# A change to a kernel

A Trainium2 kernel in raw Bass. Each change is traced through the code before it is run; then its result is given, and at the end why.

## The inputs

From the reference program:

~~~python
D_MODEL = 1024
BATCH = 1
SEQ = 512
DEPTH = 2
CHUNK = 64
N_A_LAYERS = DEPTH // 2
N_B_LAYERS = DEPTH - N_A_LAYERS
RWKV_HEAD = 64
RWKV_HEADS = D_MODEL // RWKV_HEAD
DECAY_LORA = 64
A_LORA = 64
GATE_LORA = 160
LNX_EPS = 64e-5
DA_HEAD_DIM = 64
DA_HEADS = D_MODEL // (2 * DA_HEAD_DIM)
DA_V_DIM = 2 * DA_HEAD_DIM
ROPE_DIM = DA_HEAD_DIM // 4
ROPE_THETA = 500000.0
Q_BLOCK = 128
SUBLN_EPS = 1e-5
D_FF = ((8 * D_MODEL + 3 * 256 - 1) // (3 * 256)) * 256
NORM_EPS = 1e-6
MIX_WIDTH = D_MODEL
BRANCH = MIX_WIDTH // 2
GLA_HEADS = 4
GLA_DK = BRANCH // 2 // GLA_HEADS
GLA_DV = BRANCH // GLA_HEADS
GLA_RANK = 16
GLA_TAU = 16.0
GLA_CHUNK = 64
SGU_GROUPS = 4
SGU_CHUNK = 128
SGU_CH = BRANCH // SGU_GROUPS
RET_HEADS = 4
RET_DK = BRANCH // 2 // RET_HEADS
RET_DV = BRANCH // RET_HEADS
RET_CHUNK = 128
ROPE_BASE = 10000.0
POOL_WINDOWS = (2, 4, 8, 16)
POOL_CH = BRANCH // len(POOL_WINDOWS)
DN_ALPHA = (2 * DEPTH) ** 0.25
DN_BETA = (8 * DEPTH) ** -0.25
LN_EPS = 1e-5
def setup_inputs(seed=0):
    out = dict(first_inputs(seed))
    for name, value in second_inputs(seed + 1).items():
        if name != "x":
            out[name + "_2"] = value
    return out
def setup_inputs(seed=0):
    import zlib
    import numpy as np
    out = dict(_drawn_inputs(seed))
    spreads = {}
    factors = {'rw_w1': 3.249,
     'rw_w2': 3.244,
     'rw_lnx_w': 3.751,
     'kv_g': 3.315,
     'k_norm_g': 5.156,
     'da_q_norm_g': 4.976,
     'da_lam_q2': 3.169,
     'da_subln_g': 5.336,
     'l0_b_a_2': 8.0,
     'l0_gla_norm_g_2': 3.67,
     'l0_sgu_ln_g_2': 8.0,
     'l0_sgu_ln_b_2': 31.238,
     'l0_b_s_2': 3.28,
     'l1_ret_norm_g_2': 3.806,
     'l1_pool_scale_2': 8.0,
     'l1_ln_b_2': 2.806}
    for name, (base, spread) in spreads.items():
        noise = np.random.default_rng([zlib.crc32(name.encode()), seed]).standard_normal(out[name].shape)
        drawn = base * np.exp(spread * noise) if base else spread * noise
        out[name] = __import__('jax').numpy.asarray(drawn.astype(out[name].dtype))
    for name, factor in factors.items():
        out[name] = (out[name] * factor).astype(out[name].dtype)
    return out
~~~

## The kernel

This version passes the check below. Parts that the changes do not touch are left out, as marked.

~~~python
from contextlib import ExitStack
import numpy as np
import concourse.bass as bass
from concourse import mybir
F32 = mybir.dt.float32
F32R = mybir.dt.float32r
BF16 = mybir.dt.bfloat16
I32 = mybir.dt.int32
ALU = mybir.AluOpType
ACT = mybir.ActivationFunctionType
AX = mybir.AxisListType
P = 128
S = 512
# ... lines 14 to 187 left out
        self.before = {}
# ... lines 189 to 193 left out
        self.before[key] = [self.user[b] for b in banks if b in self.user]
# ... lines 195 to 279 left out
def core_slots(tt):
# ... lines 281 to 291 left out
    for name in ("start", "X0", "N0", "center", "U0", "T0", "SY0", "N1", "spread", "YS0", "scale", "T1", "bv", "bt", "yt",
                 "N2", "X1", "T2", "U1", "N3", "SY1", "T3", "YS1", "vb", "N4", "Ak", "T4", "Rb", "T5", "bonT", "AV", "Rk",
# ... lines 294 to 298 left out
        elif name in ("bv", "vb") and 1 <= tt <= TT:
            out += [(name, tt - 1)]
        elif name in ("center", "spread", "scale", "yt") and tt >= 2:
# ... lines 302 to 304 left out
        elif name in chain and 1 <= tt <= TT:
            out += chain[name]
        elif name in mine and t:
# ... lines 308 to 311 left out
def make_jobs():
# ... lines 313 to 327 left out
    for tt in range(TT + 2):
        for what, n, *lv in core_slots(tt):
# ... lines 330 to 343 left out
            elif what in ("AV", "kt", "bt", "vb"):
# ... lines 345 to 413 left out
        for what, i in EVEN_AT.get(n, ()):
# ... lines 415 to 440 left out
        for what, i in ODD_AT.get(n, ()):
# ... lines 442 to 477 left out
def build(nc, t, out):
    JB = make_jobs()
    ctx = ExitStack()
    with ctx:
# ... lines 482 to 496 left out
        def sem(name):
            return ctx.enter_context(nc.semaphore(name))
# ... lines 499 to 535 left out
        kf = a_("kf", [P, KT, S])
# ... lines 537 to 542 left out
        sgf = a_("sgf", [P, 2, S])
# ... lines 544 to 609 left out
        ev = a_("ev", [P, TT, S])
        ega = a_("ega", [P, 4, S])
        esv = a_("esv", [P, 4, S])
        egb = a_("egb", [P, 4, S])
        elr = a_("elr", [16, S])
        gw = a_("gw", [P, 4, S])
        svt = here(a_.spot[0])("svt", [P, 2, S])
        gcum = a_("gcum", [P, 2, S])
        gend = a_("gend", [P, 2, NCH])
        keep_e = a_("keep_e", [P, S])
        en_hi = a_("en_hi", [16, S], F32R)
        en_lo = a_("en_lo", [16, S], F32R)
        wa2 = a_("wa2", [16, 256])
        ws = a_("ws", [P, 4, P])
        wsT = a_("wsT", [P, 4, P])
        bsr = a_("bsr", [1, S])
        even_end = a_.spot[0]
        b_ = here((end - 5 * size([P, S], F32)) // 32 * 32)
        kt2 = b_("kt2", [P, 2, 256])
        posi = here(b_.spot[0])("posi", [P, S], I32)
        sT = b_("sT", [P, 2, S])
        est = [b_(f"est{i}", [P, 4, P]) for i in range(2)]
        assert even_end <= (end - 5 * size([P, S], F32)) // 32 * 32, (even_end - end) / 2048
        a_ = here(arena)
        omix = a_("omix", [P, KT, S])
        oqk = a_("oqk", [P, 4, S])
        ov = a_("ov", [P, TT, S])
        ogc = a_("ogc", [P, 4, S])
        ogd = a_("ogd", [P, 4, S])
        PAD = max(POOL_WINDOWS)
        opp = a_("opp", [P, 4, PAD + S])
        csn = here(a_.spot[0])("csn", [P, 2, S])
        psh = a_("psh", [P, 2, PAD + S])
        cret = a_("cret", [P, 4 * P + 2 * S])
        oqi = a_("oqi", [P, 2, S])
        orw = a_("orw", [P, 2, S])
        pool16 = a_("pool16", [P, 16])
        wpl = a_("wpl", [P, 4, P])
        on_hi = a_("on_hi", [16, S], F32R)
        on_lo = a_("on_lo", [16, S], F32R)
        assert a_.spot[0] <= (end - 5 * size([P, S], F32)) // 32 * 32, (a_.spot[0] - end) / 2048
        a_ = here(arena)
        ost = a_("ost", [P, TT, D])
        last_rows = a_("last_rows", [1, 2 * D])
        psum = ctx.enter_context(nc.psum_tensor("psum", [P, 8, S], F32))
        cst_in = sem("cst_in")
        rows_in = sem("rows_in")
        x_in = [sem(f"x_in{i}") for i in range(4)]
        heads_in = sem("heads_in")
        keep_in = sem("keep_in")
        lvl_in = sem("lvl_in")
        raw_full = [sem("raw_full0"), sem("raw_full1")]
        hi_ready = sem("hi_ready")
        lo_ready = sem("lo_ready")
        kstep = sem("kstep")
        step_a, step_d = sem("step_a"), sem("step_d")
        job_done = sem("job_done")
        job_a, job_d = sem("job_a"), sem("job_d")
        xf_ready = sem("xf_ready")
        xhi_ready, xlo_ready = sem("xhi_ready"), sem("xlo_ready")
        sq_ready, sq_used = sem("sq_ready"), sem("sq_used")
        heads_ready = sem("heads_ready")
        dve_seq = sem("dve_seq")
        act_seq = sem("act_seq")
        pool_seq = sem("pool_seq")
        mid_f, mid_h, mid_l = sem("mid_f"), sem("mid_h"), sem("mid_l")
        lora_in = [sem("lora_in0"), sem("lora_in1")]
        lora_hi, lora_lo = sem("lora_hi"), sem("lora_lo")
        ring_half, ring_mixed = sem("ring_half"), sem("ring_mixed")
        ring_xh, ring_xl, ring_used = sem("ring_xh"), sem("ring_xl"), sem("ring_used")
        h_ready, mix_half = sem("h_ready"), sem("mix_half")
        sq_k, sq_k_used = sem("sq_k"), sem("sq_k_used")
        w_sum, w_exp = sem("w_sum"), sem("w_exp")
        k_gain, k_grow, r_decay = sem("k_gain"), sem("k_grow"), sem("r_decay")
        key_d, bon_d, bon_pe = sem("key_d"), sem("bon_d"), sem("bon_pe")
        rt_ready = sem("rt_ready")
        ff_raw, ff_prod = sem("ff_raw"), sem("ff_prod")
        kn_f, kn_h, kn_l = sem("kn_f"), sem("kn_h"), sem("kn_l")
        zero_ready = sem("zero_ready")
        eye_ready, unit_ready = sem("eye_ready"), sem("unit_ready")
        sy_done = sem("sy_done")
        s_new = sem("s_new")
        sg_h, sg_l = sem("sg_h"), sem("sg_l")
        bv_ready, y_center, y_square, y_var = sem("bv_ready"), sem("y_center"), sem("y_square"), sem("y_var")
        y_root, y_norm, z_ready = sem("y_root"), sem("y_norm"), sem("z_ready")
        ff_gate, ff_hi, ff_lo = sem("ff_gate"), sem("ff_hi"), sem("ff_lo")
        out_sem = sem("out_sem")
        hn_a, hn_pe = sem("hn_a"), sem("hn_pe")
        rope_in, lam_in = sem("rope_in"), sem("lam_in")
        lam_row, lam_ready = sem("lam_row"), sem("lam_ready")
        sc_max = sem("sc_max")
        lsq_ready = sem("lsq_ready")
        half_done, half_out = sem("half_done"), sem("half_out")
        pc_ready = sem("pc_ready")
        hn_rot = sem("hn_rot")
        small_in = sem("small_in")
        gl_a, gl_d = sem("gl_a"), sem("gl_d")
        g_state = sem("g_state")
        pad_p = sem("pad_p")
        sv_ready = sem("sv_ready")
        gate_p = sem("gate_p")
        mix_a = sem("mix_a")
        ln_x, ln_shift, ln_sq, ln_var = sem("ln_x"), sem("ln_shift"), sem("ln_sq"), sem("ln_var")
        ln_root, ln_scale, ln_zd, ln_za = sem("ln_root"), sem("ln_scale"), sem("ln_zd"), sem("ln_za")
        ln_t, ln_out, rows_last = sem("ln_t"), sem("ln_out"), sem("rows_last")
        odd_in, pos_in = sem("odd_in"), sem("pos_in")
        ang_d, ang_a = sem("ang_d"), sem("ang_a")
        rot_done = sem("rot_done")
        r_state = sem("r_state")
        win_p, win_d = sem("win_p"), sem("win_d")
        omix_a = sem("omix_a")
        def bank(i, n=S):
            return psum[:, i, 0:n]
        def job_banks(key):
            return tuple(b % 8 for b in JB.info[key][0])
        def wait_done(eng, key):
            eng.wait_ge(job_done, JB.info[key][2] + 1)
        def wait_job(eng, key):
            _, who, _, n = JB.info[key]
            eng.wait_ge(job_a if who == "A" else job_d, n)
        def wait_step(eng, s):
            who, n = PL.taken[s]
            eng.wait_ge(step_a if who == "A" else step_d, n)
        def wait_product(eng, name):
            wait_step(eng, PL.first[name] + PL.count[name] - 1)
        def wait_banks(eng, key):
            for kind, what in JB.before[key]:
                if kind == "job":
                    wait_job(eng, what)
                else:
                    wait_step(eng, what)
        def step_banks(s):
            return step_pair(s)[:2]
        def pcol(name, i=0, rows=slice(0, P)):
            return pv[rows, PV[name] + i:PV[name] + i + 1]
        def c_(name, n=P, o=0):
            return cst[:, CST[name] + o:CST[name] + o + n]
        def wv(tile):
            return tile[:, :].rearrange("p (k c) -> p k c", k=8)
        def xready(v, k):
            return 8 * v + k + 1
        def xf_count(v, k):
            return 8 * (v - sum(1 for n in NO_XF if XV[n] < v)) + k + 1
        def halves(h):
            return slice(64 * h, 64 * h + 64)
        def blocks(ap):
            return ap.rearrange("p b (k c) -> p (b k) c", c=CH)
        def whole(tile):
            return tile[:, :, :, :].rearrange("p b k c -> p (b k) c")
        def mask(name, n=2 * KT):
            at_ = CORE_MASKS.index(name)
            return lvl[:, at_:at_ + 1, :].to_broadcast([P, n, CH])
        def tile_of(a, n):
            return a[:, :, P * n:P * n + P]
        def by_head(a, n):
            return tile_of(a, n).rearrange("p k (q c) -> p k q c", c=CH)
        def per_head(i):
            return xf[:, 0, CH + 16 * i:CH + 16 * i + 16].rearrange("p (k q) -> p k q", q=2)
        def along(a):
            return a[:, :, :, None].to_broadcast([P, KT, 2, CH])
        def unit_mask(name):
            return lvl[:, None, CORE_MASKS.index(name), None, :].to_broadcast([P, 2, 4, CH])
        def stacked(lv):
            return TN0 if lv == 0 else TN[(lv + 1) % 2]
        def split_k(ap, g):
            return ap.rearrange("p b (k c) -> p b k c", c=CH)[:, :, 4 * g:4 * g + 4, :]
        def square_buffer(i):
# ... lines 777 to 925 left out
            def link(ins):
                seq[0] += 1
                ins.then_inc(pool_seq, 1)
                pool.wait_ge(pool_seq, seq[0])
# ... lines 930 to 1012 left out
        def _(act):
            seq = [0]
            def link(ins):
                seq[0] += 1
                ins.then_inc(act_seq, 1)
                act.wait_ge(act_seq, seq[0])
# ... lines 1019 to 1082 left out
            def norm_squares(i, v=None, early=None):
                for k in range(KT):
# ... lines 1085 to 1092 left out
                    act.activation(square_buffer(i)[:, k % 2, :], x[:, k, :], ACT.Square).then_inc(sq_ready, 1)
# ... lines 1094 to 1117 left out
            def layer_norm(n):
# ... lines 1119 to 1123 left out
                for p in range(2):
                    k0, k1 = ((0, 6), (6, 8))[p]
                    for tt in range(TT):
# ... lines 1127 to 1131 left out
                        act.activation(junk[:, 2 * tt:2 * tt + 2, :] if p else junk[:, k0:k1, :],
                                       token_rows(tt, k0, k1), ACT.Square, bias=yshift[:, tt:tt + 1],
# ... lines 1134 to 1191 left out
            def keys_out(i):
                s = PL.first["k"] + i
                act.wait_ge(kstep, step_end(s))
                for m in range(2):
                    last = act.activation(kf[:, 2 * i + m, :], bank(step_banks(s)[m]), ACT.Copy)
                last.then_inc(step_a, 1)
            def key_tile(k):
                act.activation(sgf[:, k % 2, :], kf[:, k, :], ACT.Square, scale=pcol("rw_k_k", k)).then_inc(sq_k, 1)
# ... lines 1200 to 1243 left out
            act.activation(sgf[0:16, 0, :], psum[0:16, 4, :], ACT.Sqrt).then_inc(job_a, 1)
# ... lines 1245 to 1247 left out
            act.activation(kn_hi[:, :], sgf[0:16, 0, :], ACT.Copy).then_inc(kn_h, 1)
# ... lines 1249 to 1252 left out
            act.activation(sgf[:, 0, :], bank(b[0]), ACT.Sigmoid)
            act.activation(sgf[96:128, 1, :], psum[96:128, b[1], :], ACT.Sigmoid).then_inc(step_a, 1)
            for i in range(4):
                s = PL.first["v"] + i
                next_slot(s)
                act.wait_ge(kstep, step_end(s))
                b = step_banks(s)
                for m in range(2):
                    last = act.activation(vt[:, 2 * m:2 * m + 2, 256 * i:256 * i + 256],
                                          psum[:, b[m], :].rearrange("p (t c) -> p t c", t=2), ACT.Copy)
                last.then_inc(step_a, 1)
            act.activation(sg_hi[:, 0, :], sgf[:, 0, :], ACT.Copy)
            act.activation(sg_hi[96:128, 1, :], sgf[96:128, 1, :], ACT.Copy).then_inc(sg_h, 1)
            act.wait_ge(lo_ready, PL.first_slot["g2"] + 1)
            for h in range(2):
                at_ = CST["ident"] + CH * h
                ins = act.activation(TN0[halves(h), :, :, 0, :, :].rearrange("p g b k c -> p (g b) k c"),
                                     cst[halves(h), None, None, at_:at_ + CH].to_broadcast([CH, 4, 4, CH]), ACT.Copy)
            ins.then_inc(eye_ready, 1)
            for tt in range(TT + 2):
                for what, n, *lv in core_slots(tt):
                    if what == "B" and n == KT:
                        wait_done(act, ("bonus",))
                        act.activation(rt[0:16, :], psum[0:16, 5, :], ACT.Copy).then_inc(job_a, 1)
                    elif what == "T":
                        key = ("T", n, *lv)
                        wait_done(act, key)
                        b = job_banks(key)[0]
                        to = stacked(lv[0] + 1)[:, lv[1], :, :, :, :]
                        if lv[0] < NLV - 2:
                            act.activation(to.rearrange("p b t k c -> p (b t k) c"),
                                           blocks(psum[:, b:b + 2, :]), ACT.Copy).then_inc(job_a, 1)
                        else:
                            to = to[:, :, 0, :, :] if lv[0] < NLV - 1 else Ti[:, lv[1], :, :, :]
                            act.activation(to.rearrange("p b k c -> p b (k c)"),
                                           psum[:, b:b + 2, 0:4 * CH], ACT.Copy).then_inc(job_a, 1)
                    elif what in ("bt", "kt"):
                        key = (what, n)
                        wait_done(act, key)
                        b = job_banks(key)[0]
                        to, m = btok if what == "bt" else ktok, P if n < TT else CH
                        act.activation(to[0:m, :].rearrange("p (b c) -> p b c", b=2), psum[0:m, b:b + 2, :],
                                       ACT.Copy).then_inc(job_a, 1)
                    elif what == "AV":
                        key = ("AV", n)
                        wait_done(act, key)
                        if n:
                            wait_job(act, ("X", 2 * n - 1))
                        b = job_banks(key)[0]
                        act.activation(whole(AV), blocks(psum[:, b:b + 2, :]), ACT.Copy).then_inc(job_a, 1)
                    elif what == "U":
                        key = ("U", n)
                        wait_done(act, key)
                        h = halves(1 - n % 2)
                        act.activation(us[h, :, :, :].rearrange("p b k c -> p (b k) c"), blocks(psum[h, 6:8, :]),
                                       ACT.Copy).then_inc(job_a, 1)
                    elif what == "YS":
                        key, h = ("Y", n), halves(n % 2)
                        wait_done(act, key)
                        act.activation(kf[h, :, P * (n // 2):P * (n // 2) + P].rearrange("p k (q c) -> p q k c", q=2),
                                       psum[h, 6:8, :].rearrange("p q (k c) -> p q k c", c=CH),
                                       ACT.Copy).then_inc(job_a, 1)
                        if n == NCH - 1:
                            high(PL.first_slot["o"] + 1)
                    elif what == "G":
                        s = PL.first["g2"] + n
                        act.wait_ge(kstep, step_end(s))
                        for m in range(2):
                            last = act.activation(gate[:, 2 * n + m, :], bank(step_banks(s)[m]), ACT.Copy)
                        last.then_inc(step_a, 1)
                    elif what == "bonT":
                        key = ("bonT", 0)
                        wait_done(act, key)
                        act.activation(xf[:, 0, 0:CH], bank(job_banks(key)[0], CH), ACT.Copy).then_inc(job_a, 1)
                    elif what == "vb":
                        key = ("vb", n)
                        wait_done(act, key)
                        b = job_banks(key)[0]
                        for k in range(KT):
                            last = act.activation(rf[:, k, P * n:P * n + P],
# ... lines 1333 to 1342 stand in the diff
                                       scale=1.0 / HN).then_inc(y_root, 1)
                    if what == "bt" and n == TT:
                        high(PL.first_slot["o"])
            act.wait_ge(z_ready, TT)
            x_high(XV["y"], rf)
            for i in range(1, 4):
                high(PL.first_slot["o"] + 1 + i)
            norm_squares(1, XV["ffn0"], PL.first_slot["gu0"] + 1)
            ffn(0)
            act.wait_ge(lam_row, 1)
            wait_done(act, ("lam",))
            act.activation(col[:, 0:2], psum[:, 7, 0:2], ACT.Exp).then_inc(job_a, 1)
            norm_squares(2, XV["qin"], PL.first_slot["q"] + 1)
            rq, rk = xf[0:16, 1, :], xf[0:16, 0, :]
            def qk_part(n):
                for what, w, i in QK_AT.get(n, ()):
                    if what == "sq":
                        wait_step(act, PL.first["q" if w == "q" else "kk"] + i // 2)
                        if w == "k" and i == 0:
                            wait_done(act, ("hsq", "q", 0))
                        act.activation(oT[:, i, :], (aq if w == "q" else ak)[:, i, :], ACT.Square).then_inc(hn_a, 1)
                    elif what == "root":
                        key = ("hsq", w, i)
                        if w == "q":
                            act.wait_ge(xlo_ready, xready(XV["kvin"], KT - 1))
                        elif i:
                            act.wait_ge(kn_l, 1 + i)
                        wait_done(act, key)
                        act.activation(rq if w == "q" else rk, psum[0:16, job_banks(key)[0], :], ACT.Sqrt,
                                       bias=cst[0:16, C_EPS6:C_EPS6 + 1], scale=1.0 / HN).then_inc(job_a, 1)
                    elif what == "inv":
                        act.wait_ge(kn_f, 2 + i)
                        if i:
                            wait_done(act, ("hinv", 2 * i - 1))
                        act.activation(n_hi[:, :], rk, ACT.Copy).then_inc(kn_h, 1)
            for n in range(72):
                if n % 8 == 0 and n:
                    next_slot(PL.first["q"] + n // 8)
                if n == 24:
                    x_high(XV["kvin"])
                qk_part(n)
            wait_job(act, ("rtT",))
            def values_out(i, m):
                for r in range(2):
                    tt = 2 * m + r
                    ins = act.activation(av[:, tt, 256 * i:256 * i + 256],
                                         psum[:, step_banks(PL.first["kv"] + i)[m], 256 * r:256 * r + 256],
                                         ACT.Copy, scale=col[:, 24 + tt:25 + tt])
                return ins
            act.wait_ge(kstep, step_end(PL.first["kv"]))
            values_out(0, 0)
            values_out(0, 1).then_inc(step_a, 1)
            for p in range(N_UNITS + 2):
                j = p // PER_STEP
                if p % PER_STEP == 0 and 1 <= j <= WOVEN:
                    act.wait_ge(kstep, step_end(PL.first["kv"] + j))
                    values_out(j, 1).then_inc(step_a, 1)
                if p % PER_STEP == 0 and j < WOVEN:
                    next_slot(PL.first["kv"] + 1 + j)
                if p % PER_STEP == PER_STEP // 2 and j < WOVEN:
                    act.wait_ge(half_done, j + 1)
                    values_out(1 + j, 0).then_inc(half_out, 1)
                if p < N_UNITS:
                    hd, tq = unit(p)
                    b = job_banks(("sc", p))
                    act.wait_ge(sc_max, p + 1)
                    for sub in range(2):
                        q = 2 * (p % 3) + sub
                        ins = act.activation(Pb[:, q, 0:P * (tq + 1)], psum[:, b[sub], 0:P * (tq + 1)], ACT.Exp,
                                             bias=col[:, 4 + q:5 + q],
                                             scale=invq[:, tq, 2 * hd + sub:2 * hd + sub + 1],
                                             accum_out=(l1s[:, tq, hd:hd + 1] if sub == 0 else col[:, 16 + q:17 + q]))
                    ins.then_inc(job_a, 1)
                if p >= 2 and unit(p - 2)[1] == TT - 1:
                    hd = unit(p - 2)[0]
                    empty(("ot", hd), oT[:, hd, :])
                if 0 <= p - 1 < N_UNITS:
                    key = ("pt", p - 1)
                    wait_done(act, key)
                    n = P * (unit(p - 1)[1] + 1)
                    act.activation(PTs[:, (p - 1) % 2, 0:n], bank(job_banks(key)[0], n), ACT.Copy).then_inc(job_a, 1)
                if p >= 2 and unit(p - 2)[1] == TT - 1:
                    hd = unit(p - 2)[0]
                    wait_job(act, ("ot", hd))
                    act.activation(aq[:, hd, :], oT[:, hd, :], ACT.Square).then_inc(hn_a, 1)
# ... lines 1428 to 1463 left out
            def even_part(n):
                for what, i in EVEN_AT.get(n, ()):
# ... lines 1466 to 1476 left out
                    elif what == "sq":
# ... lines 1478 to 1481 left out
                        act.activation(xf[:, 0, :], mix[:, i, :], ACT.Square).then_inc(hn_a, 1)
# ... lines 1483 to 1485 left out
                        act.activation(xf[:, 1, :], esv[:, i, :], ACT.Square).then_inc(hn_a, 1)
# ... lines 1487 to 1514 left out
            def odd_part(n):
                for what, i in ODD_AT.get(n, ()):
# ... lines 1517 to 1521 left out
                    elif what == "sq":
# ... lines 1523 to 1525 left out
                        act.activation(xf[:, i % 2, :], omix[:, i, :], ACT.Square).then_inc(hn_a, 1)
# ... lines 1527 to 1543 left out
        def _(dve):
            seq = [0]
            def link(ins):
                seq[0] += 1
                ins.then_inc(dve_seq, 1)
                dve.wait_ge(dve_seq, seq[0])
# ... lines 1550 to 1718 left out
            def keys(k):
                wait_step(dve, PL.first["k"] + k // 2)
                dve.wait_ge(w_exp, k + 1)
                for to in (u0, af):
                    if to is af:
                        dve.wait_ge(k_gain, k + 1)
                    dve.scalar_tensor_tensor(out=to[:, k, :], in0=kf[:, k, :], scalar=pcol("rw_k_k", k),
# ... lines 1726 to 1728 left out
                dve.tensor_tensor(kf[:, k, :], kf[:, k, :], mixk[k % 2][:, :], ALU.mult).then_inc(key_d, 1)
# ... lines 1730 to 1732 left out
                dve.tensor_tensor(kf[:, k, :], kf[:, k, :], grow[k % 2][:, :], ALU.mult).then_inc(key_d, 1)
# ... lines 1734 to 1789 left out
            kn = sgf[0:16, 0, :]
# ... lines 1791 to 1795 left out
            dve.wait_ge(kn_h, 1)
            dve.tensor_tensor(kn_lo[:, :], kn, kn_hi[:, :].bitcast(F32), ALU.subtract).then_inc(kn_l, 1)
            for k in range(KT):
                key_norm(k)
            dve.wait_ge(sg_h, 1)
            dve.tensor_tensor(sg_lo[:, 0, :], sgf[:, 0, :], sg_hi[:, 0, :].bitcast(F32), ALU.subtract)
            dve.tensor_tensor(sg_lo[96:128, 1, :], sgf[96:128, 1, :], sg_hi[96:128, 1, :].bitcast(F32),
                              ALU.subtract).then_inc(sg_l, 1)
            dve.wait_ge(lvl_in, 16)
            for tt in range(TT + 2):
                for what, n, *lv in core_slots(tt):
                    if what == "B" and n < KT:
                        if n >= 2:
                            dve.wait_ge(bon_pe, n - 1)
                        dve.scalar_tensor_tensor(out=xf[:, n % 2, :], in0=rf[:, n, :], scalar=pcol("rw_r_k", n),
                                                 in1=kf[:, n, :], op0=ALU.mult, op1=ALU.mult).then_inc(bon_d, 1)
                    elif what in ("At", "An"):
                        key = (what, n)
                        wait_done(dve, key)
                        b = job_banks(key)[0]
                        for g in range(2):
                            to = TN0[:, g, :, 1, :, :] if what == "At" else Gs[0][:, g, :, :, :]
                            ins = dve.tensor_tensor(to, split_k(psum[:, b:b + 2, :], g),
                                                    unit_mask("minus" if what == "At" else "pair0"), ALU.mult)
                        if what == "An":
                            link(ins)
                            dve.wait_ge(eye_ready, 1)
                            every = Gs[0][:, :, :, :, :].rearrange("p g b k c -> p (g b) (k c)")
                            ins = dve.tensor_tensor(every, every, TN0[:, :, :, 0, :, :].rearrange(
                                "p g b k c -> p (g b) (k c)"), ALU.add)
                        ins.then_inc(job_d, 1)
                    elif what == "N":
                        key = ("N", n, *lv)
                        wait_done(dve, key)
                        b = job_banks(key)[0]
                        dve.tensor_tensor(Gs[(lv[0] + 1) % 2][:, lv[1], :, :, :], split_k(psum[:, b:b + 2, :], 0),
                                          unit_mask(f"pair{lv[0] + 1}"), ALU.mult).then_inc(job_d, 1)
                    elif what == "Ak":
                        key = ("Ak", n)
                        wait_done(dve, key)
                        b = job_banks(key)[0]
                        dve.tensor_tensor(whole(Ak), blocks(psum[:, b:b + 2, :]), mask("strict"), ALU.mult
                                          ).then_inc(job_d, 1)
                    elif what in ("Rb", "Rk"):
                        key = (what, n)
                        wait_done(dve, key)
                        b = job_banks(key)[0]
                        dve.tensor_tensor(whole(Rb if what == "Rb" else Rk), blocks(psum[:, b:b + 2, :]), mask("incl"),
                                          ALU.mult).then_inc(job_d, 1)
                    elif what == "X":
                        key = ("X", n)
                        wait_done(dve, key)
                        wait_job(dve, ("AV", n // 2))
                        dve.tensor_tensor(xs[:, :, :], bank(job_banks(key)[0]).rearrange("p (k c) -> p k c", c=CH),
                                          AV[:, n % 2, :, :], ALU.add).then_inc(job_d, 1)
                    elif what == "YS":
                        key = ("S", n)
                        wait_done(dve, ("Y", n))
                        old, new = state[n % 2], state[(n + 1) % 2]
                        dve.tensor_tensor(new[:, :, :], bank(job_banks(key)[0]).rearrange("p (k c) -> p k c", c=CH),
                                          old[:, :, :], ALU.add).then_inc(job_d, 1)
                        wait_job(dve, key)
                        dve.tensor_tensor(new[:, :, :], new[:, :, :], pchunk[:, :, n:n + 1].to_broadcast([P, KT, CH]),
                                          ALU.mult).then_inc(s_new, 1)
                    elif what == "bv":
                        wait_job(dve, ("bonT", 0))
                        if n:
                            dve.wait_ge(y_var, n)
                        else:
                            dve.wait_ge(sg_l, 1)
                        dve.tensor_tensor(sgf[:, :, :].rearrange("p a (h c) -> p (a h) c", c=CH),
                                          vt[:, n, :].rearrange("p (h c) -> p h c", c=CH),
                                          xf[:, 0, 16 * n:16 * n + 16][:, :, None].to_broadcast([P, HEADS, CH]),
                                          ALU.mult).then_inc(bv_ready, 1)
                    elif what == "center":
                        wait_job(dve, ("Y", 2 * n + 1))
                        if n:
                            dve.wait_ge(y_center, n)
                        link(dve.tensor_reduce(per_head(0), by_head(kf, n), AX.X, ALU.add))
                        link(dve.tensor_scalar(per_head(0), per_head(0), 1.0 / HN, None, ALU.mult))
# ... lines 1876 to 1884 stand in the diff
                        dve.wait_ge(y_root, n + 1)
                        link(dve.reciprocal(per_head(1), per_head(1)))
                        dve.wait_ge(y_center, n + 1)
                        dve.tensor_tensor(by_head(kf, n), by_head(kf, n), along(per_head(1)),
                                          ALU.mult).then_inc(y_norm, 1)
                    elif what == "yt":
                        key = ("yt", n)
                        wait_done(dve, key)
                        wait_job(dve, ("vb", n))
                        wait_product(dve, "g2")
                        b = job_banks(key)[0]
                        for k in range(KT):
                            to = rf[:, k, P * n:P * n + P]
                            ins = dve.scalar_tensor_tensor(out=to, in0=psum[:, b + k // 4, P * (k % 4):P * (k % 4) + P],
                                                           scalar=pcol("rw_lnx_w", k), in1=to, op0=ALU.mult, op1=ALU.add)
                        ins.then_inc(job_d, 1)
                        wait_job(dve, key)
                        dve.tensor_tensor(tile_of(rf, n), tile_of(rf, n), tile_of(gate, n),
                                          ALU.mult).then_inc(z_ready, 1)
            for k in range(KT):
                x_low1(XV["y"], k, rf)
            residual_and_split("o", XV["ffn0"], "g_ffn", 0, 1)
            ffn(0)
            residual_and_split("dn0", XV["qin"], "g_mix", 8, 2)
            wait_job(dve, ("lam",))
            link(dve.tensor_tensor(col[:, 2:3], col[:, 1:2], col[:, 0:1], ALU.subtract))
            dve.tensor_scalar(col[:, 3:4], col[:, 2:3], -LAM_INIT, None, ALU.add)
            link(dve.tensor_scalar(col[:, 13:14], pcol("da_q_norm_g"), HN ** -0.5, None, ALU.mult))
            gains = {"q": col[:, 13:14], "k": pcol("k_norm_g")}
            for i, w in enumerate("qk"):
                dve.tensor_scalar(rotg[:, i, :], c_("rot1"), gains[w], None, ALU.mult)
            link(dve.tensor_scalar(col[:, 12:13], pcol("da_subln_g"), 1.0 - LAM_INIT, None, ALU.mult))
            def scaled(name, dst, steps):
                for i in steps:
                    s = PL.first[name] + i
                    dve.wait_ge(kstep, step_end(s))
                    for m in range(2):
                        ins = dve.tensor_tensor(dst[:, 2 * i + m, :], rt[:, :], bank(step_banks(s)[m]), ALU.mult)
                    ins.then_inc(step_d, 1)
            rk = xf[0:16, 0, :]
            def qk_part(n):
                for what, w, i in QK_AT.get(n, ()):
                    if what == "rot":
                        rotate(w, (aq if w == "q" else ak)[:, i, :], i)
                    elif what == "tq":
                        wait_done(dve, ("tq",))
                        dve.reciprocal(invq[:, :, :].rearrange("p t h -> p (t h)"),
                                       bank(job_banks(("tq",))[0], 16 * TT)).then_inc(job_d, 1)
                    elif what == "inv":
                        wait_job(dve, ("hsq", "k", i))
                        dve.reciprocal(rk, rk).then_inc(kn_f, 1)
                        dve.wait_ge(kn_h, 2 + i)
                        dve.tensor_tensor(n_lo[:, :], rk, n_hi[:, :].bitcast(F32), ALU.subtract).then_inc(kn_l, 1)
                    elif what == "hinv":
                        key_scale(i)
            def key_scale(k):
                wait_done(dve, ("hinv", k))
                dve.tensor_tensor(ak[:, k, :], ak[:, k, :], bank(job_banks(("hinv", k))[0]), ALU.mult
                                  ).then_inc(job_d, 1)
            def rotate(w, src, k):
                key = ("rot", w, k)
                n = 8 * "qk".index(w) + k + 1
                wait_step(dve, PL.first["q" if w == "q" else "kk"] + k // 2)
                link(dve.scalar_tensor_tensor(out=tq2[:, 0, :], in0=src, scalar=gains[w], in1=rope[:, 0, :],
                                              op0=ALU.mult, op1=ALU.mult))
                wait_done(dve, key)
                dve.tensor_tensor(tq2[:, 1, :], bank(job_banks(key)[0]), rope[:, 1, :], ALU.mult).then_inc(job_d, 1)
                wait_job(dve, key)
                dve.wait_ge(hn_a, n)
                dve.tensor_tensor(src, tq2[:, 0, :], tq2[:, 1, :], ALU.add).then_inc(hn_rot, 1)
                dve.wait_ge(hn_rot, n)
            for n in range(72):
                if n == 8:
                    dve.wait_ge(rope_in, 16)
                if n % 8 == 0 and n:
                    i = n // 8 - 1
                    scaled("q" if i < 4 else "kk", aq if i < 4 else ak, (i % 4,))
                if n == 24:
                    split(XV["kvin"], lambda k, f: dve.tensor_scalar(f, x[:, k, :], pcol("kv_g", k), None, ALU.mult))
                if n == 32:
# ... lines 1965 to 2198 left out
        def _(pe):
# ... lines 2200 to 2299 left out
            def beside(name, i):
                def part(k):
                    key = (name, i, k)
                    if key in HEAD_SUM_AT:
# ... lines 2304 to 2309 left out
                        pe.matmul(psum[0:16, 4, :], c_("sel64", 16, 16 * n), sgf[:, n % 2, :], start=n == 0,
# ... lines 2311 to 2366 left out
            for tt in range(TT + 2):
                for what, n, *lv in core_slots(tt):
# ... lines 2369 to 2380 left out
                    elif what == "Ak":
                        pairs("Ak", n, kf, u0, lambda q, r: r)
                    elif what == "Rb":
                        pairs("Rb", n, af, rf, lambda q, r: 1 - r)
                    elif what == "Rk":
                        pairs("Rk", n, kf, rf, lambda q, r: r)
# ... lines 2387 to 2447 left out
                    elif what in ("vb", "yt"):
                        pe.wait_ge(bv_ready if what == "vb" else y_norm, n + 1)
                        b = begin((what, n))
                        for j in range(KT):
                            from_ = (sgf[:, j // 4, P * (j % 4):P * (j % 4) + P] if what == "vb"
                                     else kf[:, j, P * n:P * n + P])
                            ins = pe.transpose(psum[:, b + j // 4, P * (j % 4):P * (j % 4) + P], from_, c_("ident"))
                        ins.then_inc(job_done, 1)
                    elif what == "kt":
                        b = begin(("kt", n))
                        for j in range(KT):
                            ins = pe.transpose(psum[:, b + j // 4, P * (j % 4):P * (j % 4) + P],
                                               kf[:, j, P * n:P * n + P], c_("ident"))
# ... lines 2461 to 2862 left out
~~~

## The check

Each version is built for the chip and then run in the instruction-level simulator with its race detector on. The run must end, and the outputs must be finite and agree with the reference within bounds. A version can fail by a data race, a semaphore race, a deadlock, NaN or inf, wrong values, a read of memory that it has not written, or a refusal by the build. The simulator fills memory that was never written with NaN and refuses most reads of bytes that still belong to an earlier tile.

## Change 1, to the kernel above

~~~diff
--- before.py
+++ after.py
@@ -1333,10 +1333,6 @@
                                                   psum[:, b + k // 4, P * (k % 4):P * (k % 4) + P], ACT.Identity,
                                                   bias=pcol("rw_lnx_b", k))
                         last.then_inc(job_a, 1)
-                    elif what == "center":
-                        act.wait_ge(y_center, n + 1)
-                        act.activation(sgf[:, :, :].rearrange("p a (b c) -> p (a b) c", c=P), tile_of(kf, n),
-                                       ACT.Square).then_inc(y_square, 1)
                     elif what == "spread":
                         act.wait_ge(y_var, n + 1)
                         act.activation(per_head(1), per_head(1), ACT.Sqrt, bias=cst[:, C_EPSL:C_EPSL + 1],
@@ -1876,9 +1872,12 @@
                         dve.tensor_tensor(by_head(kf, n), by_head(kf, n), along(per_head(0)),
                                           ALU.subtract).then_inc(y_center, 1)
                     elif what == "spread":
-                        dve.wait_ge(y_square, n + 1)
+                        dve.wait_ge(y_center, n + 1)
                         if n:
+                            wait_job(dve, ("vb", n - 1))
                             dve.wait_ge(y_norm, n)
+                        link(dve.tensor_tensor(sgf[:, :, :].rearrange("p a (b c) -> p (a b) c", c=P), tile_of(kf, n),
+                                               tile_of(kf, n), ALU.mult))
                         dve.tensor_reduce(per_head(1), sgf[:, :, :].rearrange("p a (b q c) -> p (a b) q c", q=2, c=CH),
                                           AX.X, ALU.add).then_inc(y_var, 1)
                     elif what == "scale":
~~~

### Trace

1. Hunks in order.
   - ACT: the `center` branch goes. It waited `y_center` n+1, squared kf tile n into all of `sgf`, and incremented `y_square`.
   - DVE `spread`: the `y_square` wait becomes `y_center` n+1. For n>0, `wait_job(dve, ("vb", n - 1))` is added. A linked `tensor_tensor` then squares kf tile n into `sgf`, before the reduce into `per_head(1)`.

2. Legality and counts. The multiply is F32 with input `tile_of(kf, n)` twice, shape [128, 8, 128]. The output view of `sgf` [128, 2, 512] is also [128, 8, 128]. Everything is SBUF, and both inputs start in the same partition. The removed block incremented only `y_square`, whose one printed wait is gone too. It did not touch `job_a`, so the counts behind `wait_job` stand.

3. Does the square read a settled kf? The subtract ends in `.then_inc(y_center, 1)`, and DVE now waits `y_center` n+1: 1 for n=0, 3 for n=2, 4 for n=3. The square ends in `link`, which waits on `dve_seq` before the reduce reads `sgf`. The next `bv` writes `sgf` after `dve.wait_ge(y_var, n)`, so the reduce has ended by then. The read-after-write pairs on DVE are ordered.

4. Who else uses `sgf`? The `bv` slot (DVE) writes it. The `vb` slot (PE) reads it: `from_ = (sgf[:, j // 4, ...] if what == "vb"`. By `(name, tt - 1)`, bv n and vb n run in trip tt=n+1. The center/spread group starts at `tt >= 2` in a loop of TT+2 trips; with four tiles and `z_ready` TT, this gives n=tt-2. So the last reader of `sgf` before spread n is vb n, while the new wait names vb n-1. Before the change ACT had passed `wait_done(act, key)` for vb n in its own stream before it squared tile n. That order left with the block. Does something else on DVE cover vb n?

5. First trip, n=0, tt=2. No vb wait is made. The slot list puts X0 before center and spread, and the chain runs for `1 <= tt <= TT`. DVE therefore executes `wait_done(dve, ("X", 2))` in trip 2. PE issued vb 0 in trip 1, ahead of X 2, and both increment `job_done`. The Trainium skill's TensorE page states that matmuls complete in program order, so reaching X 2's count means that the vb 0 transposes have read `sgf`. Ordered through X.

6. Middle trip, n=2, tt=4. TT = 512/128 = 4, so the chain still runs: X 6 comes before spread 2 on DVE and after vb 2 (trip 3) on PE. The same argument covers vb 2. The added wait names only vb 1.

7. Last trip, n=3, tt=5. `1 <= tt <= TT` is false, so X, U and YS have no entries. DVE goes to center 3, whose first wait is `wait_job(dve, ("Y", 7))`, a `job_a` count set by ACT in slot YS1 of trip 4. The list reads `"YS1", "vb"`, so that copy precedes vb 3 on ACT and its product precedes vb 3 on PE. It says nothing of vb 3.

8. Remaining waits on that path: `y_center` 3 and then 4 are DVE's own; `("vb", 2)` belongs to an earlier trip; `y_norm` 3 is DVE's own from scale 2. `dve_seq` links are local. Could DVE meet a later `job_done` at the end of trip 4? After vb the list has N4, Ak, T4, Rb, T5, bonT, AV, Rk, kt. These prepare a tile for the next trip's chain, and there is no tile 4 or trip-5 chain. The exact condition (`name in mine and t`) is partly left out. The bt job with n=TT is evacuated by ACT, not DVE.

9. Follow the last tile. DVE writes bv 3 into `sgf` and signals `bv_ready` 4. PE later starts eight transposes from `sgf` for vb 3, after the wait inside its `begin`. Meanwhile DVE passes Y 7, runs center 3 and writes squares over all of `sgf`. No increment made after the vb 3 transposes is waited for by DVE before that write. The first DVE wait that covers it is `wait_job(dve, ("vb", n))` in `yt`, after the write. This is an unordered write against a PE read.

10. Other places: `per_head(1)` keeps its `y_norm` wait before the reduce, and ACT's root still waits `y_var` n+1. No wait is left without a producer, so no hang appears.

11. Weighing: tiles 0 to 2 are ordered by X; tile 3 has only a wait one tile too old. The forecast is a data race on `sgf` between DVE's square in spread 3 and PE's vb 3 transposes. Stale or overwritten values would be its consequence, met later than the detector's report. The remaining doubt is the left-out slot conditions for trip 4.

Verdict before the run: it fails with a data race (chance of passing: 10 in 100).

### Result

The version failed with a data race.

~~~text
RaceCondition: Single-core race (core 0)
WRITE(sgf_86) without proper synchronization with prior op READ(sgf_86) which is PE instruction #4231, but this WRITE is only synchronized with PE instructions through #4230.
Prior Instruction I-10757 :  PE Matmult wait:S[job_a]>=111 out=[dt.float32@psum_set+3072:[[4096, 128], [1, 128]]] in=[dt.float32@cst_52_set:[[1480, 128], [1, 128]], dt.float32@sgf_86_set:[[1024, 128], [1, 128]]] start_tensor_calc=True stop_tensor_calc=True is_transpose=True tile_size=(128, 128) tile_position=(0, 0) 
Current Instruction I-4129 : DVE TensorTensor wait:S[y_norm]>=3 out=[dt.float32@sgf_86_set:[[1024, 128], [1, 1024]]] in=[dt.float32@kf_80_set+384:[[4096, 128], [512, 8], [1, 128]], dt.float32@kf_80_set+384:[[4096, 128], [512, 8], [1, 128]]] op=AluOpType.mult  update:S[dve_seq]++1
~~~

## Trying a fix

Step 9 found this fault. The READ is PE #4231, the first vb 3 transpose, behind `job_a` 111. The WRITE is DVE I-4129, squaring kf tile 3 (`+384`) after `y_norm` 3. Its coverage ends at PE #4230, because the added wait names vb 2.

~~~diff
--- before.py
+++ after.py
@@ -1874,6 +1874,6 @@
                     elif what == "spread":
                         dve.wait_ge(y_center, n + 1)
+                        wait_job(dve, ("vb", n))
                         if n:
-                            wait_job(dve, ("vb", n - 1))
                             dve.wait_ge(y_norm, n)
                         link(dve.tensor_tensor(sgf[:, :, :].rearrange("p a (b c) -> p (a b) c", c=P), tile_of(kf, n),
~~~

ACT raises vb n's `job_a` count after waiting for all eight transposes, so every square, tile 0 included, now follows its last reader of `sgf`. The `vb` slot is one trip before `spread` n on PE and ACT, so the wait should close no cycle. `yt` already uses the same key and no count changes. A hidden second race through the removed `y_square` edge is the small remaining risk. Chance of passing: 93 in 100.

The patched version passed the check.

The pass confirms that ordering `spread` n behind vb n removes the reported race; the patched version was not run on a chip. The patch cures the fault. It also holds DVE for ACT's evacuation, where `wait_done(dve, ("vb", n))` would order the transposes alone. The first try's "because the added wait names vb 2" is inexact: `("Y", 7)` already carried DVE's coverage past vb 2. `y_square` stays declared but unused.

## Why change 1 failed

Before the change ACT ran `wait_done(act, key)` for vb 3 in its own stream, later squared in `center` and raised `y_square`, for which DVE waited; that chain protected `sgf`. The deciding rule is from the Trainium skill's overview: engines run in parallel and are ordered only by semaphores. On a chip the transposes could read squares in place of the bonus values, so harm is possible there too; not run.

The trace in hindsight. The forecast of the trace was right, and by the true cause; steps 7 to 9 decided it. Step 9 is false in "The first DVE wait that covers it is `wait_job(dve, ("vb", n))` in `yt`". `dve.wait_ge(y_root, n + 1)` in `scale` covers it earlier, because ACT raises `y_root` after its vb 3 evacuation; inside `yt`, `wait_done(dve, key)` also comes first. All of these follow the write, so the finding stands. Steps 5, 6 and 8 leaned on the partly left-out slot lists. The message settles step 8's doubt for tile 3, and the patched version's pass fits that reading.

To carry over. When a buffer's overwrite moves to another engine, list the waits the old engine had already passed in its own stream. For each one that the overwrite still needs, check that some wait of the new engine covers it for the same tile index, directly or, as X does for tiles 0 to 2, through later work of the reader. Check the last trip too, where the next tile's waits are absent.
